# A change to a kernel

A Trainium2 kernel in raw Bass for eight cores. Each change is traced through the code before it is run; then its result is given, and at the end why.

## The inputs

From the reference program:

~~~python
D_MODEL = 1024
BATCH = 4
SEQ = 4096
DEPTH = 1
EPS = 1e-6
NEG = -1e30
CHUNK = 128
A_GROUPS = 4
A_WIDTH = D_MODEL
A_GROUP_W = A_WIDTH // A_GROUPS
B_PATTERNS = ((128, 1), (512, 4), (2048, 16))
B_NPAT = len(B_PATTERNS)
B_HEADS = 8
B_HEAD_DIM = 64
B_WIDTH = B_HEADS * B_HEAD_DIM
B_QKV = B_NPAT * 3 * B_WIDTH
N_IN = 3 * A_WIDTH + B_QKV + B_WIDTH + 2 * D_MODEL
def setup_inputs(seed: int = 0) -> dict:
    key = jax.random.key(seed)
    ks = jax.random.split(key, 12)
    f32 = jnp.float32
    x = jax.random.normal(ks[0], (BATCH, SEQ, D_MODEL), f32)
    norm_g = 1.0 + 0.02 * jax.random.normal(ks[1], (DEPTH, D_MODEL), f32)
    w_in = jax.random.normal(ks[2], (DEPTH, D_MODEL, N_IN), f32) * D_MODEL ** -0.5
    a_ws = jax.random.normal(ks[3], (DEPTH, A_GROUPS, CHUNK, CHUNK), f32) * CHUNK ** -0.5
    a_bs = 1.0 + 0.02 * jax.random.normal(ks[4], (DEPTH, A_GROUPS, CHUNK), f32)
    a_ln_g = 1.0 + 0.02 * jax.random.normal(ks[5], (DEPTH, A_WIDTH), f32)
    a_ln_b = 0.02 * jax.random.normal(ks[6], (DEPTH, A_WIDTH), f32)
    b_qn_g = 1.0 + 0.02 * jax.random.normal(ks[7], (DEPTH, B_NPAT, B_HEAD_DIM), f32)
    b_kn_g = 1.0 + 0.02 * jax.random.normal(ks[8], (DEPTH, B_NPAT, B_HEAD_DIM), f32)
    w_oa = jax.random.normal(ks[9], (DEPTH, A_WIDTH, D_MODEL), f32) * A_WIDTH ** -0.5
    w_ob = jax.random.normal(ks[10], (DEPTH, B_WIDTH, D_MODEL), f32) * B_WIDTH ** -0.5
    w_out = jax.random.normal(ks[11], (DEPTH, D_MODEL, D_MODEL), f32) * D_MODEL ** -0.5
    return {"x": x, "norm_g": norm_g, "w_in": w_in, "a_ws": a_ws, "a_bs": a_bs,
            "a_ln_g": a_ln_g, "a_ln_b": a_ln_b, "b_qn_g": b_qn_g, "b_kn_g": b_kn_g,
            "w_oa": w_oa, "w_ob": w_ob, "w_out": w_out}
~~~

## The kernel

This version passes the check below. Parts that the changes do not touch are left out, as marked.

~~~python
from dataclasses import dataclass, field
import numpy as np
import concourse.bass as bass
import concourse.mybir as mybir
from concourse.bass_utils import run_bass_kernel_spmd
F32 = mybir.dt.float32
BF16 = mybir.dt.bfloat16
ALU = mybir.AluOpType
AF = mybir.ActivationFunctionType
D = 1024
T = 2048
NCH = T // 128
# ... lines 13 to 15 left out
COL_U, COL_V, COL_G = 0, 1024, 2048
COL_QKV = 3072
COL_BG = 3072 + 4608
COL_GA = COL_BG + 512
COL_GB = COL_GA + 1024
C_MN, C_MH, C_TRIL, C_ID, C_BD, C_ONE = 0, 512, 1024, 1152, 1280, 1408
C_W = 1536
F_LNG, F_LNB, F_GQ, F_GK, F_EPS, F_EPS64, F_W = 0, 8, 16, 19, 22, 23, 24
# ... lines 24 to 31 stand in the diff
class Part:
    kind: str
    i: int = 0
    hp: int = 0
    p: int = 0
    step: int = 0
    g: int = 0
    n: int = 512
    t0: int = 0
    halo: bool = False
    is_k: bool = False
    slot: int = 0
    after: int = 0
    blocks: tuple = ()
    weights: tuple = ()
    source: str = ""
    rows: int = 8
    col: int = 0
    banks: list = field(default_factory=list)
class Order:
    def __init__(self):
        self.parts = []
        self.count = {}
        self.pend = []
        self.at = 0
        self.bank_queue = [(b, None) for b in range(8)]
        self.loads = []
        self.let_go = []
        self.step_w = {}
        self.fin_w = {}
# ... lines 62 to 66 left out
        self.own_at = {}
        self.halo_at = {}
# ... lines 69 to 74 stand in the diff
        return n
    def bank(self, part):
        assert self.bank_queue, part
        part.banks.append(self.bank_queue.pop(0))
    def release(self, bank, sem, value):
        self.bank_queue.append((bank[0], (sem, value)))
# ... lines 81 to 89 left out
    def flush(self, tag=None):
        keep = []
        for e in self.pend:
            if tag is None or e[2] == tag:
                e[1]()
# ... lines 95 to 118 stand in the diff
            n = self.number("p0a")
            pool = self.x_slots["halo" if halo else "own"]
            slot = pool.pop(0)
            pool.append(slot)
            part = Part("p0a", i=n, t0=ci, halo=halo, slot=slot, after=self.x_busy.get(slot, 0))
# ... lines 124 to 133 left out
    def qk(self, step, hp, p, is_k, halo, t0, n, col):
        box = {}
# ... lines 136 to 165 left out
    def att(self, step, hp, p, pair, lag):
# ... lines 167 to 176 left out
        def second():
# ... lines 178 to 184 left out
            self.release(part.banks[0], "acc_ok", m + 1)
        return lambda: self.submit(first, second, lag=lag, tag="att")
# ... lines 187 to 199 stand in the diff
        for s0 in range(0, nh, 512):
            n = min(512, nh - s0)
            tasks.append(self.qk(s, hp, p, True, True, T - nh + s0, n, s0 // d))
        for g in range(4):
            tasks.append(self.qk(s, hp, p, True, False, g * 512, 512, 128 + g * 512 // d))
# ... lines 205 to 208 left out
        for q0 in range(0, len(queries), 2):
            pair = queries[q0:q0 + 2]
            need = max(r * (nbo + 1) + cc + 1 for r, cc in pair) // 4
            while nv < len(vs) and nv <= need:
                rest.append(vs[nv])
                nv += 1
# ... lines 215 to 220 stand in the diff
            part = Part("fin1", i=k, hp=hp, g=g)
            self.uses(part, (self.fin_w[hp],), "bg_mm", k + 1)
            self.bank(part)
            self.parts.append(part)
            self.release(part.banks[0], "sg_ok", k + 1)
# ... lines 226 to 231 left out
        part = Part("a1", i=tc)
# ... lines 233 to 237 left out
        self.parts.append(Part(kind, i=i))
    def spatial(self, tc):
        part = Part("sp", i=tc)
# ... lines 241 to 248 left out
    def ug(self, j, g, loads):
        box = {}
# ... lines 251 to 259 left out
        def second():
            n = self.number("ug2")
            self.parts.append(Part("ug2", i=n, p=j, g=g, banks=list(box["ps"])))
            self.release(box["ps"][1], "m2_ok", n + 1)
        self.submit(first, second, lag=1)
    def mix(self, j, g, loads):
        box = {}
# ... lines 267 to 284 stand in the diff
        def first():
            part = Part("f1", i=tc)
            self.bank(part)
            self.bank(part)
            self.parts.append(part)
# ... lines 290 to 295 left out
def order_of_work():
    o = Order()
    own = [o.chunk(ci, False) for ci in range(NCH)]
    halo = [o.chunk(ci, True) for ci in range(NCH)]
# ... lines 300 to 309 stand in the diff
        halo[pend_halo.pop(0)]()
    pend_halo = list(range(11, -1, -1))
# ... lines 312 to 317 stand in the diff
        halo[pend_halo.pop(0)]()
    o.flush()
    o.lag_qk = 2
    q, now = o.step(0, 2, lag=5)
    for task in q:
        task()
# ... lines 324 to 329 stand in the diff
        for i, task in enumerate(now):
            task()
# ... lines 332 to 349 stand in the diff
                o.plain("a0_load", 0)
                while pend_fin:
                    pend_fin.pop(0)()
        now = after
    o.flush()
# ... lines 355 to 361 stand in the diff
            o.bank(p)
            o.release(p.banks[0], "wt_ok", 1)
# ... lines 364 to 387 left out
    for G in range(4):
        for k in range(4):
# ... lines 390 to 402 left out
            if G == 3:
                for _ in range(2):
                    j, g = early.pop(0)
                    o.ug(j, g, ug_loads[j])
                    done.add((j, g))
# ... lines 408 to 415 stand in the diff
        if j == 6:
            mix_load(0)
        for g in range(4):
            if (j, g) not in done:
                o.ug(j, g, ug_loads[j])
# ... lines 421 to 432 left out
class Memory:
# ... lines 434 to 438 left out
    def at(self, name, shape, dtype, off):
        size = int(np.prod(shape[1:])) * (2 if dtype == BF16 else 4)
        assert off % 32 == 0 and off + size <= self.TOP - self.BASE, (name, off, size)
        self.made += 1
        t = self.nc.alloc_sbuf_tensor_at(f"{name}_{self.made}", list(shape), dtype, offset=self.BASE + off)
        return t, off + (size + 31) // 32 * 32
    def ring(self, name, n, shape, dtype, off):
        out = []
        for i in range(n):
            t, off = self.at(f"{name}{i}", shape, dtype, off)
            out.append(t)
        return out, off
class Queue:
    def __init__(self, engine):
        self.engine = engine
        self.passed = {}
    def wait_ge(self, sem, value):
        if self.passed.get(id(sem), 0) < value:
            self.engine.wait_ge(sem, value)
            self.passed[id(sem)] = value
COMPUTE_SEMS = (
# ... lines 460 to 470 stand in the diff
    def __init__(self):
        self.nc = nc = bass.Bass("TRN2", target_bir_lowering=False)
        given = lambda name, shape: nc.dram_tensor(name, list(shape), F32, kind="ExternalInput").ap()
        self.xo = given("xo", (T, D))
        self.xh = given("xh", (T, D))
        self.w = {"w_in": given("w_in", (D, N_IN)), "w_oa": given("w_oa", (D, D)), "w_ob": given("w_ob", (512, D)),
                  "w_out": given("w_out", (D, D))}
        self.g_bc = given("g_bc", (128, D))
        self.aws = given("aws", (128, 4, 128))
        self.bsb = given("bsb", (128, 4, 128))
# ... lines 481 to 494 stand in the diff
        self.pool_program()
        self.tensor_program()
# ... lines 497 to 500 left out
    def semaphore(self, name):
        cm = self.nc.semaphore(name)
        s = cm.__enter__()
        self.held.append(cm)
        return s
    def place(self):
        m = Memory(self.nc)
        self.bank = [self.nc.alloc_psum_tensor(f"pb{i}", [128, 512], F32) for i in range(8)]
        self.cb, off = m.at("cbf", [128, C_W], BF16, 0)
        self.cft, off = m.at("cf", [128, F_W], F32, off)
        self.ybT, off = m.at("ybT", [128, 4, T], BF16, off)
        self.hTo, off = m.at("hTo", [128, 8, T], BF16, off)
        self.wr, off = m.ring("wr", NW, [128, 8, 128], BF16, off)
        base = off
        self.hTh, off = m.at("hTh", [128, 8, T], BF16, base)
        qk_base = off
        qT0, off = m.at("qT", [128, T], BF16, off)
        kT0, off = m.at("kT", [128, 2 * T], BF16, off)
        self.sq, off = m.ring("sq", NSQ, [128, 512], BF16, off)
        self.lr, off = m.ring("lr", NLR, [128, 512], F32, off)
        self.Vaug, off = m.at("Vaug", [128, 32, 2, 128], BF16, off)
        p0 = off
        self.gbc, off = m.at("gbc", [128, D], F32, off)
        self.xt, off = m.ring("xt", NXT, [128, D], F32, off)
        self.junk, off = m.at("junk", [128, D], BF16, off)
        self.hb, off = m.ring("hb", NHB, [128, D], BF16, off)
# ... lines 527 to 533 stand in the diff
        self.sg, _ = m.ring("sg", NSG, [128, 512], F32, sg)
        self.ty, off = m.ring("ty", NTY, [128, 512], F32, off)
        e_base = off
        self.E, off = m.ring("E", NE, [128, 2, 2, 2, 128], BF16, off)
# ... lines 538 to 543 stand in the diff
        self.cst, off = m.at("cst", [128, 8, 128], F32, off)
        self.awst, off = m.at("aws", [128, 4, 128], F32, qk_base)
        self.bsbt, off = m.at("bsb", [128, 4, 128], F32, off)
        self.wm, off = m.at("wm", [128, 4, 128], BF16, off)
        self.Wv, off = m.at("Wv", [128, 8, 1024], BF16, acc0)
        self.vg, _ = m.ring("vg", NVG, [128, 1024], F32, base)
        self.sT, a_tmp = m.at("sT", [128, 8, T], F32, base + 32768)
        self.vn, off = m.ring("vn", NVN, [128, 1024], BF16, off)
        self.sta, off = m.ring("sta", NSA, [128, 64], F32, off)
        assert off <= e_base and a_tmp <= acc0
        self.yaT, _ = m.at("yaT", [128, 8, T], BF16, base)
        self.gu, off = m.ring("gu", 2, [128, 512], F32, a_tmp)
        self.t2, off = m.ring("tg2", 2, [128, 512], F32, off)
        self.m2, off = m.ring("m2", 2, [128, 512], F32, off)
# ... lines 558 to 565 stand in the diff
        self.ot, off = m.ring("ot", 3, [128, D], F32, off)
        self.maskN = self.cb[:, C_MN:C_MN + 512]
# ... lines 568 to 576 left out
    def last_scores_on_buf(self, step):
        before = step - 1 if step < 3 else step - 2
        if step == 3:
            return 0
        return 2 * self.order.pairs_of_step.get(before, 0)
    def k_view(self, step, p):
        d = PATTERNS[p][1]
        return self.buf_of(step)[1][:, 0:d * (128 + T // d)].rearrange("p (r j) -> p r j", r=d)
# ... lines 585 to 591 stand in the diff
    def sync_program(self):
        nc, S, q = self.nc, self.sem, Queue(self.nc.sync)
        pairs = self.order.count["att1"]
        nc.sync.dma_start(out=self.cft[:], in_=self.cf).then_inc(S["cf_in"], 16)
        for part in self.order.parts:
            i = part.i
            if part.kind == "p0a":
                if part.after:
                    q.wait_ge(S["hb_ok"], part.after)
                src = self.xh if part.halo else self.xo
                nc.sync.dma_start(out=self.xt[part.slot][:], in_=src[part.t0 * 128:(part.t0 + 1) * 128, :]).then_inc(
                    self.x_in[part.slot], 16)
            elif part.kind == "a0_load":
# ... lines 605 to 610 stand in the diff
                    self.stored[i % 3], 16)
        for k in range(3):
            q.wait_ge(self.stored[k], 16 * len(range(k, NCH, 3)))
    def pool_program(self):
        nc, S, q, gp = self.nc, self.sem, Queue(self.nc.gpsimd), self.nc.gpsimd
        w3 = lambda name, c0, n: self.w[name].rearrange("(kc p) c -> p kc c", p=128)[:, :, c0:c0 + n]
        gp.dma_start(out=self.cb[:], in_=self.cbf).then_inc(S["cb_in"], 16)
# ... lines 618 to 626 stand in the diff
                q.wait_ge(S["yb_ok"], 12)
                for n in range(2):
                    gp.dma_start(out=self.Wv[:, :, n * 512:(n + 1) * 512], in_=w3("w_in", COL_V + n * 512, 512)).then_inc(
# ... lines 630 to 635 left out
            elif part.kind == "wout_load":
                q.wait_ge(S["ya_ok"], 32)
# ... lines 638 to 640 left out
            elif part.kind == "c2":
                q.wait_ge(S["ya_ok"], 32)
                q.wait_ge(S["m1_ok"], i + 1)
                q.wait_ge(S["mm_ok"], i + 1)
                gp.tensor_tensor(self.mT[:, part.p, part.g * 512:(part.g + 1) * 512], self.m1[i % 2][:], self.mm[i % 2][:],
                                 ALU.add).then_inc(S["mt_ok"], 1)
    def tensor_program(self):
        S, q, tn = self.sem, Queue(self.nc.tensor), self.nc.tensor
        o = self.order
        def own(bank):
            if bank[1] is not None:
                name, value = bank[1]
                q.wait_ge(S[name], value)
            return self.bank[bank[0]]
        for part in o.parts:
            kind, i = part.kind, part.i
            if kind == "p0b":
# ... lines 658 to 660 left out
                for kc in range(8):
                    ins = tn.transpose(tv[:, kc, :], self.hb[i % NHB][:, kc * 128:(kc + 1) * 128], self.ident)
                ins.then_inc(S["tp_mm"], 1)
            elif kind == "qk1":
                w, loaded, value = self.weight(part.weights[0])
                q.wait_ge(loaded, value)
                q.wait_ge(S["hT_ok"], self.chunks_in(part.halo, part.t0, part.t0 + part.n))
                ps = own(part.banks[0])
                src = self.hTh if part.halo else self.hTo
                for kc in range(8):
                    ins = tn.matmul(ps[:, 0:part.n], w[:, kc, :], src[:, kc, part.t0:part.t0 + part.n], start=(kc == 0),
# ... lines 672 to 678 left out
            elif kind == "v":
                w, loaded, value = self.weight(part.weights[0])
                q.wait_ge(loaded, value)
                ps = own(part.banks[0])
                d = PATTERNS[part.p][1]
                for bi, (r, cb) in enumerate(part.blocks):
# ... lines 685 to 687 left out
                    src = self.hTh if halo else self.hTo
                    for kc in range(8):
                        ins = tn.matmul(ps[:, bi * 128:(bi + 1) * 128], src[:, kc, ssl(first + r, 128, d)], w[:, kc, :],
                                        start=(kc == 0), stop=(kc == 7))
                ins.then_inc(S["v_mm"], 1)
            elif kind == "att1":
# ... lines 694 to 696 left out
                for bi, (r, cc) in enumerate(part.blocks):
                    for pc in range(2):
                        for h in range(2):
                            rows = slice(64 * h, 64 * h + 64)
                            k0, c0 = 128 * (cc + pc), (bi * 2 + pc) * 128
                            ins = tn.matmul(sb[h][:, c0:c0 + 128], kv[rows, r, k0:k0 + 128],
                                            qv[rows, r, 128 * cc:128 * cc + 128], start=True, stop=True)
                            if bi == 1 and pc == 1:
                                ins.then_inc(S["sc_mm"], 1)
            elif kind == "att2":
# ... lines 707 to 709 left out
                for bi, (r, cc) in enumerate(part.blocks):
                    q.wait_ge(S["mk_ok"], 2 * i + bi + 1)
                    for h in range(2):
                        for pc in range(2):
                            blk = r * (nbo + 1) + cc + pc
                            c0 = (bi * 2 + h) * 128
                            q.wait_ge(S["v_ok"], o.v_of_group[part.step, blk // 4])
# ... lines 717 to 730 stand in the diff
                for g in range(4):
                    ins = tn.transpose(tv[:, g, :], self.wm[:, g, :], self.ident)
                ins.then_inc(S["wt_mm"], 1)
            elif kind == "a0_2":
                q.wait_ge(S["wt_ok"], 1)
                ps = own(part.banks[0])
                for g in range(4):
                    ins = tn.matmul(ps[:, g * 128:(g + 1) * 128], self.ones_m, self.WT[:, g, :], start=True, stop=True)
                ins.then_inc(S["rowsum_mm"], 1)
            elif kind == "a1":
                for n in range(2):
                    q.wait_ge(S[f"wv_in{n}"], 16)
                    ps = own(part.banks[n])
                    for kc in range(8):
                        ins = tn.matmul(ps[:], self.hTo[:, kc, i * 128:(i + 1) * 128], self.Wv[:, kc, n * 512:(n + 1) * 512],
                                        start=(kc == 0), stop=(kc == 7))
                    ins.then_inc(S["vp_mm"], 1)
            elif kind == "sp":
                q.wait_ge(S["vn_ok"], i + 1)
                q.wait_ge(S["wt_ok"], 1)
                for jb in range(2):
                    ps = own(part.banks[jb])
                    for jj in range(4):
                        j = jb * 4 + jj
                        ins = tn.matmul(ps[:, jj * 128:(jj + 1) * 128], self.vn[i % NVN][:, j * 128:(j + 1) * 128],
                                        self.WT[:, j // 2, :], start=True, stop=True)
                    ins.then_inc(S["sp_mm"], 1)
            elif kind == "ug1":
                for n in range(2):
                    w, loaded, value = self.weight(part.weights[n])
                    q.wait_ge(loaded, value)
                    ps = own(part.banks[n])
                    for kc in range(8):
                        ins = tn.matmul(ps[:], w[:, kc, :], self.hTo[:, kc, part.g * 512:(part.g + 1) * 512], start=(kc == 0),
                                        stop=(kc == 7))
# ... lines 766 to 778 stand in the diff
                    ins.then_inc(S["c1_mm"], 1)
            elif kind == "f1":
                q.wait_ge(S["mt_ok"], 32)
                for n in range(2):
                    q.wait_ge(S[f"wo_in{n}"], 16)
                    ps = own(part.banks[n])
                    for kc in range(8):
                        ins = tn.matmul(ps[:], self.mT[:, kc, i * 128:(i + 1) * 128], self.wout[:, kc, n * 512:(n + 1) * 512],
                                        start=(kc == 0), stop=(kc == 7))
                    ins.then_inc(S["fo_mm"], 1)
    def scalar_program(self):
        nc, S, q, sc = self.nc, self.sem, Queue(self.nc.scalar), self.nc.scalar
        o = self.order
        n_qk, n_c1 = o.count["qk2"], o.count["c1"]
        x_use = [0] * (NXT + 2)
        sc.dma_start(out=self.gbc[:], in_=self.g_bc).then_inc(S["g_in"], 16)
        q.wait_ge(S["cf_in"], 16)
        for part in o.parts:
            kind, i = part.kind, part.i
            if kind == "p0a":
                x_use[part.slot] += 1
                q.wait_ge(self.x_in[part.slot], 16 * x_use[part.slot])
# ... lines 801 to 803 left out
                sc.activation(self.junk[:], xt[:], AF.Square, accum_out=st[:, 0:1]).then_inc(S["p0_ssq"], 1)
                q.wait_ge(S["p0_ssq"], i + 1)
                sc.activation(st[:, 1:2], st[:, 0:1], AF.Ln, bias=self.eps, scale=1.0 / D).then_inc(S["p0_ln"], 1)
                q.wait_ge(S["p0_ln"], i + 1)
                sc.activation(st[:, 2:3], st[:, 1:2], AF.Exp, scale=-0.5).then_inc(S["p0_rstd"], 1)
            elif kind == "qk1":
# ... lines 810 to 812 left out
                sc.activation(self.sq[i % NSQ][:, 0:part.n], self.bank[part.banks[0][0]][:, 0:part.n], AF.Square).then_inc(
                    S["sq_ok"], 1)
            elif kind == "qk2":
# ... lines 816 to 819 left out
                sc.activation(lr, self.bank[part.banks[1][0]][:, 0:part.n], AF.Ln, bias=self.eps64, scale=1.0).then_inc(
                    S["ln_ok"], 1)
                q.wait_ge(S["ln_ok"], i + 1)
                sc.activation(lr, lr, AF.Exp, scale=-0.5).then_inc(S["rs_ok"], 1)
            elif kind == "att1":
                if i >= NE:
                    q.wait_ge(S["pv_mm"], i + 1 - NE)
                for h in range(2):
                    q.wait_ge(S["sc_mm"], 2 * i + h + 1)
                    sc.activation(self.E[i % NE][:, h].rearrange("p b c q -> p (b c q)"), self.bank[part.banks[h][0]][:],
# ... lines 830 to 838 stand in the diff
                q.wait_ge(S["acc_ok"], o.pairs_of_step[3 * part.hp + 2])
                if i >= NTY:
                    q.wait_ge(S["yb_ok"], i + 1 - NTY)
                sc.activation(ty[0:64, :], acc[64:128, 0, tsl], AF.Ln).then_inc(S["ty_ln"], 1)
                sc.activation(ty[64:128, :], acc[0:64, 1, tsl], AF.Ln).then_inc(S["ty_ln"], 1)
                q.wait_ge(S["ty_ln"], 2 * i + 2)
                sc.activation(ty[:], ty[:], AF.Exp, scale=-1.0).then_inc(S["ty_ex"], 1)
# ... lines 846 to 853 left out
            elif kind == "ln":
                st = self.sta[i % NSA]
                q.wait_ge(S["ag_ok"], 4 * i + 4)
                sc.activation(st[:, 48:52], st[:, ssl(57, 4, 2)], AF.Ln, bias=self.eps, scale=1.0).then_inc(S["lnv_ok"], 1)
                q.wait_ge(S["lnv_ok"], i + 1)
                sc.activation(st[:, 52:56], st[:, 48:52], AF.Exp, scale=-0.5).then_inc(S["lnr_ok"], 1)
            elif kind == "ev":
                q.wait_ge(S["yb_ok"], 16)
                q.wait_ge(S["sp_mm"], 2 * i + 1)
                sc.activation(self.sT[:, 0:4, i * 128:(i + 1) * 128],
                              self.bank[part.banks[0][0]][:].rearrange("p (j i) -> p j i", j=4), AF.Copy).then_inc(S["s0_ok"], 1)
            elif kind == "ug1":
                if i >= 2:
                    q.wait_ge(S["ya_ok"], i - 1)
                q.wait_ge(S["ug_mm"], 2 * i + 1)
                sc.activation(self.gu[i % 2][:], self.bank[part.banks[0][0]][:], AF.Gelu_apprx_tanh).then_inc(S["gu_ok"], 1)
# ... lines 870 to 886 stand in the diff
    def vector_program(self):
        nc, S, q, ve = self.nc, self.sem, Queue(self.nc.vector), self.nc.vector
        o = self.order
        v_aug = list(self.Vaug[:].ap[0])
        cst_p = list(self.cst[:].ap[0])
        ve.memset(self.Vaug[:], 1.0).then_inc(S["va_set"], 1)
        q.wait_ge(S["cf_in"], 16)
        q.wait_ge(S["g_in"], 16)
        for part in o.parts:
            kind, i = part.kind, part.i
            if kind == "p0a":
                q.wait_ge(S["p0_rstd"], i + 1)
                if i >= NHB:
                    q.wait_ge(S["tp_mm"], i + 1 - NHB)
                ve.scalar_tensor_tensor(self.hb[i % NHB][:], self.xt[part.slot][:], self.st[i % NST][:, 2:3], self.gbc[:],
                                        ALU.mult, ALU.mult).then_inc(S["hb_ok"], 1)
            elif kind == "p0b":
                q.wait_ge(S["tp_mm"], i + 1)
                tv = self.bank[part.banks[0][0]][:].bitcast(BF16).rearrange("p (k t) -> p k t", k=8)
                dst = self.hTh if part.halo else self.hTo
                ve.tensor_copy(dst[:, :, part.t0 * 128:(part.t0 + 1) * 128], tv).then_inc(S["hT_ok"], 1)
            elif kind == "qk2":
# ... lines 909 to 912 left out
                if part.step == 3:
                    q.wait_ge(S["hb_ok"], 2 * NCH)
# ... lines 915 to 932 left out
            elif kind == "att1":
                q.wait_ge(S["ex_ok"], 2 * i + 2)
                q.wait_ge(S["cb_in"], 16)
                for bi, (r, cc) in enumerate(part.blocks):
                    mk = self.maskH if cc == 0 else self.maskN
                    ev = self.E[i % NE][:, :, bi].rearrange("p h c q -> p h (c q)")
                    ve.tensor_tensor(ev, ev, mk.rearrange("p (h x) -> p h x", h=2), ALU.mult).then_inc(S["mk_ok"], 1)
            elif kind == "att2":
# ... lines 941 to 947 left out
                if part.p == 0:
                    if part.hp >= 2:
                        q.wait_ge(S["yb_ok"], 4 * (part.hp - 1))
                    if part.hp == 1:
                        q.wait_ge(S["hb_ok"], 2 * NCH)
                    ve.tensor_copy(av, ov).then_inc(S["acc_ok"], 1)
                else:
                    q.wait_ge(S["acc_ok"], o.pairs_of_step[part.step - 1])
# ... lines 956 to 965 stand in the diff
                q.wait_ge(S["ty_ex"], i + 1)
                ve.tensor_tensor(ty[0:64, :], ty[0:64, :], acc[0:64, 0, tsl], ALU.mult).then_inc(S["ty_mul"], 1)
                ve.tensor_tensor(ty[64:128, :], ty[64:128, :], acc[64:128, 1, tsl], ALU.mult).then_inc(S["ty_mul"], 1)
                q.wait_ge(S["ty_mul"], 2 * i + 2)
                q.wait_ge(S["sg_ok"], i + 1)
                ve.scalar_tensor_tensor(self.ybT[:, part.hp, tsl], ty[:], 0.5, self.sg[i % NSG][:], ALU.mult, ALU.mult).then_inc(
                    S["yb_ok"], 1)
            elif kind == "a0_0":
                q.wait_ge(S["aws_in"], 16)
                for g in range(4):
                    ins = ve.tensor_tensor(self.wm[:, g, :], self.awst[:, g, :], self.trilW, ALU.mult)
                ins.then_inc(S["wm_ok"], 1)
            elif kind == "a0_1":
# ... lines 979 to 981 left out
                ve.tensor_copy(self.WT[:], tv[:, 0:4, :]).then_inc(S["wt_ok"], 1)
            elif kind == "a0_3":
                q.wait_ge(S["rowsum_mm"], 1)
                q.wait_ge(S["bsb_in"], 16)
                ps = self.bank[part.banks[0][0]]
                for j in range(8):
                    g = j // 2
                    ins = ve.scalar_tensor_tensor(self.cst[:, j, :], ps[:, g * 128:(g + 1) * 128],
                                                  self.cft[:, F_LNB + j:F_LNB + j + 1], self.bsbt[:, g, :], ALU.mult, ALU.add)
                ins.then_inc(S["cst_ok"], 1)
            elif kind == "a1":
                k, st = i % 4, self.sta[(i // 4) % NSA]
                q.wait_ge(S["yb_ok"], 16)
                for n in range(2):
                    q.wait_ge(S["vg_ok"], 2 * i + n + 1)
                    ve.bn_stats(st[:, 12 * k + 6 * n:12 * k + 6 * n + 6], self.vg[i % NVG][:, n * 512:(n + 1) * 512]).then_inc(
                        S["bn_ok"], 1)
                q.wait_ge(S["bn_ok"], 2 * i + 2)
                ve.bn_aggr(st[:, 56 + 2 * k:58 + 2 * k], st[:, 12 * k:12 * k + 12]).then_inc(S["ag_ok"], 1)
# ... lines 1001 to 1011 left out
            elif kind == "ug2":
# ... lines 1013 to 1019 left out
                ve.scalar_tensor_tensor(self.sa[i % 2][:].rearrange("p (a i) -> p a i", a=4),
                                        self.sT[:, j, tsl].rearrange("p (a i) -> p a i", a=4),
                                        self.cft[:, F_LNG + j:F_LNG + j + 1], bass.AP(self.cst, j * 128, [cst_p, [0, 4], [1, 128]]),
                                        ALU.mult, ALU.add).then_inc(S["sa_ok"], 1)
                pg = self.bank[part.banks[1][0]]
                q.wait_ge(S["t2_ok"], i + 1)
                ve.scalar_tensor_tensor(self.m2[i % 2][:], self.t2[i % 2][:], 1.0, pg[:], ALU.add, ALU.mult).then_inc(S["m2_ok"], 1)
                q.wait_ge(S["gm_ok"], i + 1)
                q.wait_ge(S["m2_ok"], i + 1)
                q.wait_ge(S["vn_ok"], NCH)
                ve.scalar_tensor_tensor(self.yaT[:, j, tsl], self.gu[i % 2][:], 0.5, self.m2[i % 2][:], ALU.mult,
                                        ALU.mult).then_inc(S["ya_ok"], 1)
# ... lines 1032 to 1044 stand in the diff
                if i >= 3:
                    q.wait_ge(self.stored[i % 3], 16 * (i // 3))
                for n in range(2):
                    q.wait_ge(S["fo_mm"], 2 * i + n + 1)
                    ve.scalar_tensor_tensor(self.ot[i % 3][:, n * 512:(n + 1) * 512], self.bank[part.banks[n][0]][:], 0.5,
                                            self.xf[i % 3][:, n * 512:(n + 1) * 512], ALU.mult, ALU.add).then_inc(S["ot_ok"], 1)
# ... lines 1051 to 1091 left out
    for core in range(8):
# ... lines 1093 to 1100 left out
    for core in range(8):
# ... lines 1102 to 1104 left out
~~~

## The check

Each version is built for the chip and then run in the instruction-level simulator with its race detector on. The run must end, and the outputs must be finite and agree with the reference within bounds. A version can fail by a data race, a semaphore race, a deadlock, NaN or inf, wrong values, a read of memory that it has not written, or a refusal by the build. The simulator fills memory that was never written with NaN and refuses most reads of bytes that still belong to an earlier tile.

## Change 1, to the kernel above

~~~diff
--- before.py
+++ after.py
@@ -24,8 +24,9 @@
 NW = 8
 NXT, NHB, NST = 4, 4, 3
 NSQ, NLR, NE = 4, 3, 4
-NTG, NSG, NTY = 2, 4, 2
+NSG, NTY = 4, 2
 NVG, NVN, NSA = 8, 6, 3
+FILL_EARLY, FILL, FILL_TURN = 0.25, 0.33, 1.0
 def ssl(start, n, step):
     return slice(start, start + (n - 1) * step + 1, step)
 @dataclass
@@ -69,6 +70,10 @@
         self.x_slots = {"own": list(range(NXT + 2)), "halo": list(range(NXT))}
         self.x_busy = {}
         self.lag_qk = 1
+        self.turn = -1
+        self.n_dense = 0
+        self.fills = 0
+        self.credit = 0.0
     def number(self, kind):
         n = self.count.get(kind, 0)
         self.count[kind] = n + 1
@@ -95,24 +100,34 @@
             else:
                 keep.append(e)
         self.pend = keep
-    def load(self, source, col, rows=8):
+    def load(self, source, col, slot, rows=8):
         k = len(self.loads)
-        self.loads.append((source, col, rows))
+        mine = [i for i, at in enumerate(self.loads) if at[0] == slot]
+        self.loads.append((slot, len(mine) + 1))
         self.let_go.append(None)
-        self.parts.append(Part("w_load", i=k, source=source, col=col, rows=rows, slot=k % NW))
+        self.parts.append(Part("w_load", i=k, source=source, col=col, rows=rows, slot=slot, after=mine[-1] if mine else -1))
         return k
+    def in_turn(self, source, col, rows=8):
+        self.turn += 1
+        return self.load(source, col, self.turn % NW, rows)
+    def dense(self, col):
+        self.n_dense += 1
+        return self.load("w_in", col, 6 + self.n_dense % 2)
     def uses(self, part, loads, sem, value):
         part.weights = loads
         for k in loads:
             self.let_go[k] = (sem, value)
-    def weights_of(self, hp, p):
-        if (hp, p) not in self.step_w:
+    def weights_of(self, s, q_and_k=True, v=True):
+        if s < 12:
+            hp, p = s // 3, s % 3
             c = COL_QKV + p * 1536 + hp * 128
-            self.step_w[hp, p] = (self.load("w_in", c), self.load("w_in", c + 512), self.load("w_in", c + 1024))
-        return self.step_w[hp, p]
+            have = self.step_w.setdefault((hp, p), [None, None, None])
+            for n in ((0, 1) if q_and_k else ()) + ((2,) if v else ()):
+                if have[n] is None:
+                    have[n] = self.load("w_in", c + 512 * n, 2 * n + s % 2)
     def gate_weights(self, hp):
         if hp not in self.fin_w:
-            self.fin_w[hp] = self.load("w_in", COL_BG + hp * 128)
+            self.fin_w[hp] = self.load("w_in", COL_BG + hp * 128, NW)
         return self.fin_w[hp]
     def chunk(self, ci, halo):
         def first():
@@ -187,13 +202,11 @@
     def step(self, hp, p, prefetch=True, lag=3):
         tasks, rest = [], []
         s = hp * 3 + p
-        if p == 2:
-            self.gate_weights(hp)
         d = PATTERNS[p][1]
         nbo = NCH // d
-        self.weights_of(hp, p)
-        if s + 1 < 12 and prefetch:
-            self.weights_of((s + 1) // 3, (s + 1) % 3)
+        self.weights_of(s)
+        if prefetch:
+            self.weights_of(s + 1, v=s < 3)
         for g in range(4):
             tasks.append(self.qk(s, hp, p, False, False, g * 512, 512, g * 512 // d))
         nh = 128 * d
@@ -215,6 +228,19 @@
             rest.append(self.att(s, hp, p, pair, lag))
         rest += vs[nv:]
         return tasks, rest
+    def fill(self, share):
+        self.credit += share
+        while self.credit >= 1 and self.fills < 64:
+            self.credit -= 1
+            k = self.fills
+            self.fills += 1
+            if k % 4 == 0:
+                self.fill_w = self.dense(COL_GA + k // 4 * 128)
+            part = Part("fill", i=k, p=k // 4, g=k % 4)
+            self.uses(part, (self.fill_w,), "gp_mm", k + 1)
+            self.bank(part)
+            self.parts.append(part)
+            self.release(part.banks[0], "gp_act" if k % 2 else "gp_dve", k // 2 + 1)
     def gate(self, hp, g):
         def first():
             k = self.number("fin1")
@@ -267,18 +293,16 @@
         def first():
             n = self.number("c1")
             part = Part("c1", i=n, p=j, g=g)
-            self.uses(part, loads, "c1_mm", 4 * n + 4)
-            for _ in range(4):
+            self.uses(part, loads, "c1_mm", 2 * n + 2)
+            for _ in range(2):
                 self.bank(part)
             self.parts.append(part)
             box["ps"] = part.banks
-            self.release(part.banks[0], "ta_ok", n + 1)
-            self.release(part.banks[1], "tb_ok", n + 1)
         def second():
             n = self.number("c2")
             self.parts.append(Part("c2", i=n, p=j, g=g, banks=list(box["ps"])))
-            self.release(box["ps"][2], "m1_ok", n + 1)
-            self.release(box["ps"][3], "mm_ok", n + 1)
+            self.release(box["ps"][0], "m1_ok", n + 1)
+            self.release(box["ps"][1], "mm_ok", n + 1)
         self.submit(first, second, lag=1)
     def last(self, tc):
         box = {}
@@ -300,10 +324,11 @@
     q, rest = o.step(0, 0, prefetch=False)
     for task in (own[0:8] + [q[0]] + own[8:12] + [q[1]] + own[12:16] + [q[2], halo[15], halo[14], q[3]]):
         task()
-    o.weights_of(0, 1)
+    o.weights_of(1)
     pend_halo = [13, 12]
     for i, task in enumerate(q[4:] + rest):
         task()
+        o.fill(FILL_EARLY)
         if i % 4 == 3 and pend_halo:
             halo[pend_halo.pop(0)]()
     while pend_halo:
@@ -312,6 +337,7 @@
     q, rest = o.step(0, 1)
     for i, task in enumerate(q + rest):
         task()
+        o.fill(FILL_EARLY)
         if i % 2 == 1 and pend_halo:
             halo[pend_halo.pop(0)]()
     while pend_halo:
@@ -324,6 +350,8 @@
     pend_fin = []
     for n in range(2, 12):
         hp, p = n // 3, n % 3
+        if p == 2:
+            o.gate_weights(hp)
         nq, after = o.step((n + 1) // 3, (n + 1) % 3, lag=5 if n + 2 < 12 else 3) if n + 1 < 12 else ([], [])
         o.flush(tag="qk")
         qi = 0
@@ -332,18 +360,22 @@
             if qi < len(nq):
                 nq[qi]()
                 qi += 1
+            o.fill(FILL)
             if i % 3 == 2 and pend_fin:
                 pend_fin.pop(0)()
         for task in nq[qi:]:
             task()
         while pend_fin:
             pend_fin.pop(0)()
+        o.weights_of(n + 2, q_and_k=False)
         if n == 9:
             o.plain("wv_load", 0)
         if p == 2:
             for g in range(4):
                 o.gate(hp, g)()
+            o.fill(FILL_TURN)
             o.flush(tag="att")
+            o.fill(FILL_TURN if hp < 3 else 64)
             pend_fin = [o.merge(hp, g) for g in range(4)]
             if hp == 3:
                 o.flush()
@@ -355,7 +387,7 @@
     ug_loads = {}
     def ug_load(j):
         if j < 8 and j not in ug_loads:
-            ug_loads[j] = (o.load("w_in", COL_U + j * 128), o.load("w_in", COL_G + j * 128))
+            ug_loads[j] = (o.in_turn("w_in", COL_U + j * 128), o.in_turn("w_in", COL_G + j * 128))
     def a0(part):
         p = Part(f"a0_{part}")
         if part == 1:
@@ -408,8 +440,7 @@
     mix_loads = {}
     def mix_load(j):
         if j < 8 and j not in mix_loads:
-            mix_loads[j] = (o.load("w_in", COL_GA + j * 128), o.load("w_in", COL_GB + j * 128),
-                            o.load("w_oa", j * 128), o.load("w_ob", j * 128, rows=4))
+            mix_loads[j] = (o.in_turn("w_oa", j * 128), o.in_turn("w_ob", j * 128, rows=4))
     ug_load(0)
     for j in range(8):
         ug_load(j + 1)
@@ -460,11 +491,11 @@
     "p0_ssq", "p0_ln", "p0_rstd", "hb_ok", "tp_mm", "hT_ok",
     "qk_mm", "sq_ok", "ss_mm", "ln_ok", "rs_ok", "qk_ok",
     "va_set", "v_mm", "v_ok", "sc_mm", "ex_ok", "mk_ok", "pv_mm", "acc_ok",
-    "bg_mm", "tg_ok", "sg_ok", "ty_ln", "ty_ex", "ty_mul", "yb_ok",
+    "bg_mm", "tg_ok", "gp_mm", "gp_act", "gp_dve", "sg_ok", "ty_ln", "ty_ex", "ty_mul", "yb_ok",
     "wm_ok", "wt_mm", "wt_ok", "rowsum_mm", "cst_ok",
     "vp_mm", "vg_ok", "bn_ok", "ag_ok", "lnv_ok", "lnr_ok", "vn_ok", "sp_mm", "s0_ok", "s1_ok",
     "ug_mm", "gu_ok", "t2_ok", "sa_ok", "gm_ok", "m2_ok", "ya_ok",
-    "c1_mm", "ta_ok", "tb_ok", "m1_ok", "mm_ok", "mt_ok", "fo_mm", "ot_ok",
+    "c1_mm", "th_ok", "m1_ok", "mm_ok", "mt_ok", "fo_mm", "ot_ok",
 )
 DMA_SEMS = ("cf_in", "cb_in", "g_in", "wv_in0", "wv_in1", "aws_in", "bsb_in", "wo_in0", "wo_in1")
 class Program:
@@ -481,14 +512,17 @@
         self.cbf = given("cbf", (128, C_W))
         self.cf = given("cf", (128, F_W))
         self.out = nc.dram_tensor("out", [T, D], F32, kind="ExternalOutput").ap()
+        self.gates = nc.dram_tensor("gates", [2, 8, 4, 128, 512], F32, kind="Internal").ap()
         self.order = order_of_work()
         self.held = []
         self.sem = {}
         for name in COMPUTE_SEMS + DMA_SEMS:
             self.sem[name] = self.semaphore(name)
-        self.w_in = [self.semaphore(f"w_in{i}") for i in range(NW)]
+        self.w_in = [self.semaphore(f"w_in{i}") for i in range(NW + 1)]
         self.x_in = [self.semaphore(f"x_in{i}") for i in range(NXT + 2)]
         self.xf_in = [self.semaphore(f"xf_in{i}") for i in range(3)]
+        self.g_out = [self.semaphore(f"g_out{i}") for i in range(2)]
+        self.g_back = [self.semaphore(f"g_back{i}") for i in range(4)]
         self.stored = [self.semaphore(f"stored{i}") for i in range(3)]
         self.place()
         self.sync_program()
@@ -527,7 +561,7 @@
         self.st, off = m.ring("st", NST, [128, 4], F32, off)
         acc0 = off
         acc_a, off = m.at("acc", [128, 2, T], F32, off)
-        self.tg, off = m.ring("tg", NTG, [128, 512], F32, off)
+        self.gs, off = m.ring("gs", 2, [128, 512], F32, off)
         sg = off
         xtx, off = m.ring("xtx", 2, [128, D], F32, sg)
         self.xt = self.xt + xtx
@@ -538,6 +572,9 @@
         qT1, off = m.at("qT1", [128, T], BF16, p0)
         kT1, off = m.at("kT1", [128, 2 * T], BF16, off)
         acc_b, off = m.at("acc1", [128, 2, T], F32, off)
+        late, off = m.at("wr_late", [128, 8, 128], BF16, off)
+        assert off <= acc0
+        self.wr = self.wr + [late]
         self.qk_bufs = ((qT0, kT0), (qT1, kT1))
         self.accs = (acc_a, acc_b)
         self.WT, off = m.at("WT", [128, 4, 128], BF16, e_base)
@@ -558,8 +595,7 @@
         self.sa, off = m.ring("sa2", 2, [128, 512], F32, off)
         self.mT, off = m.at("mT", [128, 8, T], BF16, base + 32768)
         self.wout, off = m.at("wout", [128, 8, 1024], BF16, off)
-        self.ta, off = m.ring("ta", 2, [128, 512], F32, off)
-        self.tb, off = m.ring("tbb", 2, [128, 512], F32, off)
+        self.gl, off = m.ring("gl", 4, [128, 2, 512], F32, base + 65536)
         self.m1, off = m.ring("m1", 2, [128, 512], F32, off)
         self.mm, off = m.ring("m2c", 2, [128, 512], F32, off)
         self.xf, off = m.ring("xf", 3, [128, D], F32, base)
@@ -585,7 +621,8 @@
     def q_view(self, step, p):
         return self.buf_of(step)[0][:].rearrange("p (r j) -> p r j", r=PATTERNS[p][1])
     def weight(self, k):
-        return self.wr[k % NW], self.w_in[k % NW], 16 * (k // NW + 1)
+        slot, nth = self.order.loads[k]
+        return self.wr[slot], self.w_in[slot], 16 * nth
     def chunks_in(self, halo, t0, t1):
         at = self.order.halo_at if halo else self.order.own_at
         return max(at[ci] for ci in range(t0 // 128, (t1 - 1) // 128 + 1))
@@ -605,6 +642,19 @@
                 q.wait_ge(S["sc_mm"], 2 * pairs)
                 nc.sync.dma_start(out=self.awst[:], in_=self.aws).then_inc(S["aws_in"], 16)
                 nc.sync.dma_start(out=self.bsbt[:], in_=self.bsb).then_inc(S["bsb_in"], 16)
+            elif part.kind == "fill":
+                q.wait_ge(S["gp_act" if i % 2 else "gp_dve"], i // 2 + 1)
+                nc.sync.dma_start(out=self.gates[part.p // 8, part.p % 8, part.g], in_=self.gs[i % 2][:]).then_inc(
+                    self.g_out[i % 2], 16)
+            elif part.kind == "c1":
+                for n in range(2):
+                    q.wait_ge(self.g_out[n], 16 * 32)
+                q.wait_ge(S["ya_ok"], 32)
+                if i >= 4:
+                    q.wait_ge(S["m1_ok"], i - 3)
+                    q.wait_ge(S["mm_ok"], i - 3)
+                nc.sync.dma_start(out=self.gl[i % 4][:], in_=self.gates[:, part.p, part.g].rearrange("w p c -> p w c")).then_inc(
+                    self.g_back[i % 4], 16)
             elif part.kind == "f2":
                 q.wait_ge(S["ot_ok"], 2 * i + 2)
                 nc.sync.dma_start(out=self.out[i * 128:(i + 1) * 128, :], in_=self.ot[i % 3][:]).then_inc(
@@ -618,9 +668,11 @@
         for part in self.order.parts:
             i = part.i
             if part.kind == "w_load":
-                if i >= NW:
-                    name, value = self.order.let_go[i - NW]
+                if part.after >= 0:
+                    name, value = self.order.let_go[part.after]
                     q.wait_ge(S[name], value)
+                elif part.slot == NW:
+                    q.wait_ge(S["tp_mm"], 2 * NCH)
                 gp.dma_start(out=self.wr[part.slot][:, 0:part.rows, :], in_=w3(part.source, part.col, 128)).then_inc(
                     self.w_in[part.slot], 16)
             elif part.kind == "wv_load":
@@ -717,14 +769,14 @@
                             ins = tn.matmul(po[:, c0:c0 + 128], self.Vaug[:, blk, h, :], E[:, h, bi, pc, :], start=(pc == 0),
                                             stop=(pc == 1))
                 ins.then_inc(S["pv_mm"], 1)
-            elif kind == "fin1":
+            elif kind == "fin1" or kind == "fill":
                 w, loaded, value = self.weight(part.weights[0])
                 q.wait_ge(loaded, value)
                 ps = own(part.banks[0])
                 for kc in range(8):
                     ins = tn.matmul(ps[:], w[:, kc, :], self.hTo[:, kc, part.g * 512:(part.g + 1) * 512], start=(kc == 0),
                                     stop=(kc == 7))
-                ins.then_inc(S["bg_mm"], 1)
+                ins.then_inc(S["bg_mm" if kind == "fin1" else "gp_mm"], 1)
             elif kind == "a0_1":
                 q.wait_ge(S["wm_ok"], 1)
                 tv = own(part.banks[0])[:].bitcast(BF16).rearrange("p (k t) -> p k t", k=8)
@@ -766,13 +818,11 @@
                     ins.then_inc(S["ug_mm"], 1)
             elif kind == "c1":
                 tsl = slice(part.g * 512, (part.g + 1) * 512)
-                for n, (src, rows) in enumerate(((self.hTo, 8), (self.hTo, 8), (self.yaT, 8), (self.ybT, 4))):
+                q.wait_ge(S["ya_ok"], 32)
+                q.wait_ge(S["yb_ok"], 16)
+                for n, (src, rows) in enumerate(((self.yaT, 8), (self.ybT, 4))):
                     w, loaded, value = self.weight(part.weights[n])
                     q.wait_ge(loaded, value)
-                    if n == 2:
-                        q.wait_ge(S["ya_ok"], 32)
-                    if n == 3:
-                        q.wait_ge(S["yb_ok"], 16)
                     ps = own(part.banks[n])
                     for kc in range(rows):
                         ins = tn.matmul(ps[:], w[:, kc, :], src[:, kc, tsl], start=(kc == 0), stop=(kc == rows - 1))
@@ -830,9 +880,14 @@
                                   AF.Exp, scale=8.0).then_inc(S["ex_ok"], 1)
             elif kind == "fin1":
                 q.wait_ge(S["bg_mm"], i + 1)
-                if i >= NTG:
-                    q.wait_ge(S["sg_ok"], i + 1 - NTG)
-                sc.activation(self.tg[i % NTG][:], self.bank[part.banks[0][0]][:], AF.Tanh, scale=0.5).then_inc(S["tg_ok"], 1)
+                if i >= NSG:
+                    q.wait_ge(S["yb_ok"], i + 1 - NSG)
+                sc.activation(self.sg[i % NSG][:], self.bank[part.banks[0][0]][:], AF.Tanh, scale=0.5).then_inc(S["tg_ok"], 1)
+            elif kind == "fill" and i % 2 == 1:
+                q.wait_ge(S["gp_mm"], i + 1)
+                if i >= 2:
+                    q.wait_ge(self.g_out[1], 16 * (i // 2))
+                sc.activation(self.gs[1][:], self.bank[part.banks[0][0]][:], AF.Copy).then_inc(S["gp_act"], 1)
             elif kind == "fin2":
                 acc, tsl = self.accs[part.hp % 2], slice(part.g * 512, (part.g + 1) * 512)
                 ty = self.ty[i % NTY]
@@ -870,17 +925,10 @@
                 q.wait_ge(S["ug_mm"], 2 * i + 2)
                 sc.activation(self.t2[i % 2][:], self.bank[part.banks[1][0]][:], AF.Tanh, scale=0.5).then_inc(S["t2_ok"], 1)
             elif kind == "c1":
-                q.wait_ge(S["ya_ok"], 32)
-                if i >= 2:
-                    q.wait_ge(S["m1_ok"], i - 1)
-                q.wait_ge(S["c1_mm"], 4 * i + 1)
-                sc.activation(self.ta[i % 2][:], self.bank[part.banks[0][0]][:], AF.Tanh, scale=0.5).then_inc(S["ta_ok"], 1)
-                if i >= 2:
-                    q.wait_ge(S["mm_ok"], i - 1)
-                q.wait_ge(S["c1_mm"], 4 * i + 2)
-                sc.activation(self.tb[i % 2][:], self.bank[part.banks[1][0]][:], AF.Tanh, scale=0.5).then_inc(S["tb_ok"], 1)
+                q.wait_ge(self.g_back[i % 4], 16 * (i // 4 + 1))
+                sc.activation(self.gl[i % 4][:], self.gl[i % 4][:], AF.Tanh, scale=0.5).then_inc(S["th_ok"], 1)
             elif kind == "f1":
-                q.wait_ge(S["c1_mm"], 4 * n_c1)
+                q.wait_ge(S["c1_mm"], 2 * n_c1)
                 if i >= 3:
                     q.wait_ge(S["ot_ok"], 2 * (i - 2))
                 sc.dma_start(out=self.xf[i % 3][:], in_=self.xo[i * 128:(i + 1) * 128, :]).then_inc(self.xf_in[i % 3], 16)
@@ -956,10 +1004,13 @@
                     ve.tensor_tensor(av, ov, av, ALU.add).then_inc(S["acc_ok"], 1)
             elif kind == "fin1":
                 q.wait_ge(S["tg_ok"], i + 1)
-                if i >= NSG:
-                    q.wait_ge(S["yb_ok"], i + 1 - NSG)
-                ve.scalar_tensor_tensor(self.sg[i % NSG][:], self.tg[i % NTG][:], 1.0, self.bank[part.banks[0][0]][:], ALU.add,
+                ve.scalar_tensor_tensor(self.sg[i % NSG][:], self.sg[i % NSG][:], 1.0, self.bank[part.banks[0][0]][:], ALU.add,
                                         ALU.mult).then_inc(S["sg_ok"], 1)
+            elif kind == "fill" and i % 2 == 0:
+                q.wait_ge(S["gp_mm"], i + 1)
+                if i >= 2:
+                    q.wait_ge(self.g_out[0], 16 * (i // 2))
+                ve.tensor_copy(self.gs[0][:], self.bank[part.banks[0][0]][:]).then_inc(S["gp_dve"], 1)
             elif kind == "fin2":
                 acc, tsl = self.accs[part.hp % 2], slice(part.g * 512, (part.g + 1) * 512)
                 ty = self.ty[i % NTY]
@@ -1032,13 +1083,12 @@
             elif kind == "c2":
                 if i >= 2:
                     q.wait_ge(S["mt_ok"], i - 1)
-                q.wait_ge(S["ta_ok"], i + 1)
-                q.wait_ge(S["c1_mm"], 4 * i + 3)
-                ve.scalar_tensor_tensor(self.m1[i % 2][:], self.ta[i % 2][:], 1.0, self.bank[part.banks[2][0]][:], ALU.add,
+                q.wait_ge(S["th_ok"], i + 1)
+                q.wait_ge(S["c1_mm"], 2 * i + 1)
+                ve.scalar_tensor_tensor(self.m1[i % 2][:], self.gl[i % 4][:, 0, :], 1.0, self.bank[part.banks[0][0]][:], ALU.add,
                                         ALU.mult).then_inc(S["m1_ok"], 1)
-                q.wait_ge(S["tb_ok"], i + 1)
-                q.wait_ge(S["c1_mm"], 4 * i + 4)
-                ve.scalar_tensor_tensor(self.mm[i % 2][:], self.tb[i % 2][:], 1.0, self.bank[part.banks[3][0]][:], ALU.add,
+                q.wait_ge(S["c1_mm"], 2 * i + 2)
+                ve.scalar_tensor_tensor(self.mm[i % 2][:], self.gl[i % 4][:, 1, :], 1.0, self.bank[part.banks[1][0]][:], ALU.add,
                                         ALU.mult).then_inc(S["mm_ok"], 1)
             elif kind == "f2":
                 q.wait_ge(self.xf_in[i % 3], 16 * (i // 3 + 1))
~~~

### Trace

1. The diff, hunk by hunk.
   - Constants: `NTG` goes; `FILL_EARLY`, `FILL` and `FILL_TURN` come.
   - `Order`: new counters. `load` takes an explicit slot, and `after` names the previous load in that slot. `weights_of` uses slots 0 to 5, `dense` 6 and 7, and the gate weights slot 8.
   - `step`: prefetch split into q/k and v.
   - `fill`: 64 gate matmul parts, each with one bank, `gp_mm`, `gp_act` and `gp_dve`.
   - `mix`: two banks and two weights instead of four.
   - `order_of_work`: fill calls, `in_turn` loads, two mix loads per j.
   - Semaphores: `gp_*`, `th_ok`, `g_out[2]`, `g_back[4]`, `w_in[8]`; `ta_ok` and `tb_ok` go. New DRAM tensor `gates`.
   - SBUF: `gs` replaces `tg`; `wr_late` sits after `acc1`; `gl` at `base + 65536` replaces `ta`/`tb`.
   - Programs: sync stores the gates and loads them back; pool uses `after`; tensor runs fill and a shorter c1; scalar does tanh into `sg`, odd fills and tanh on `gl`; vector does even fills and c2 from `gl`.

2. Weight slots. Can a w_load on the pool queue wait for a later part? `weights_of(s + 1, v=s < 3)` puts q and k in slots `(s + 1) % 2` and `2 + (s + 1) % 2`.
   - First trips: step 0 takes 0, 2, 4, and step 1 takes 1, 3, 5, with `after` -1.
   - Middle trip, n = 3: step 4 is created and q/k of step 5 load, with step 3's as predecessors; those qk tasks ran during n = 2. The v weights of step 5 load at the end of n = 3, after step 3's v tasks.
   - Last trips: `weights_of(12)` and `weights_of(13)` do nothing, because of `if s < 12`.
   - `weight(k)` returns `16 * nth`, the count of loads in that slot, matching one increment of 16 per load.
   The slot traffic runs forward only. The unprinted lines of `qk` and `v` that consume `step_w` cannot be checked.

3. `wr_late`. From p0: gbc 4096, xt 16384, junk 2048 and hb 8192 end at p0+30720; st adds 3 × 32, so acc0 = p0+30816. On the other side qT1 4096 + kT1 8192 + acc1 16384 = 28672, and late ends at 30720. The assert `off <= acc0` holds by 96 bytes. Late covers exactly hb[3]. Its first load waits `S["tp_mm"], 2 * NCH` = 32, which is all transposes, and hb[3] has no later reader. Later gate loads wait on `bg_mm` through `let_go`. sT covers it later, but only after `yb_ok` 16. The overlap is closed.

4. `gs` and the fill chain. Fill 0 goes to vector and gs[0], fill 1 to scalar and gs[1].
   - Sync waits `gp_dve` 1 for fill 0, then stores with `g_out[0]` += 16.
   - Fill 2 waits `g_out[0]` ≥ 16 before rewriting gs[0].
   - Fill 62 waits 16 × 31 = 496.
   One store per buffer is in flight, so no two DMAs share a count; the Trainium skill's "DMA: Bandwidth & Descriptors" warns against that sharing. Only one engine reads each fill bank, and the next owner waits `gp_dve` or `gp_act` at `k // 2 + 1`.
   Does a fill read hTo before it exists? The first fill follows q[3], whose qk1 on the same tensor queue waits `hT_ok` for chunks 12 to 15. Vector produced the earlier own chunks first, provided `submit` emits `first` at once (its lines are left out).
   Sync, vector and tensor depend only on earlier parts here.

5. `sg` written by scalar. sg aliases xtx, so are the xtx reads over? Vector reads x slots 4 and 5 in p0a. fin1 waits `bg_mm`, whose matmul on the tensor queue follows all transposes of those chunks, and they need their hb. Reuse waits `yb_ok` ≥ i − 3, and fin2 is the last reader. Vector updates in place after `tg_ok`, with PSUM as its only PSUM tensor input. Nothing is open there.

6. c1 banks and counts. `c1_mm` gains 2 per part, `let_go` uses 2n+2, vector waits 2i+1 and 2i+2, and f1 waits `2 * n_c1` = 64. Banks are released on `m1_ok` and `mm_ok`, which vector raises after its read. m1 reuse is still held by `mt_ok` i − 1. These agree.

7. gates back into `gl`. Sync waits `g_out[n]` ≥ 16 × 32 = 512, the full 32 stores each, so DRAM is complete. gl[i % 4] reload waits `m1_ok`/`mm_ok` ≥ i − 3, meaning c2 of i − 4 has read it. Scalar waits `g_back[i % 4]` at 16(i//4+1), one DMA in flight per slot; the in-place tanh raises `th_ok`. Within the ring the order is complete.

8. Where `gl` lies. `self.mT` is [128, 8, 2048] BF16 at base+32768: 8 × 2048 × 2 = 32768 bytes, ending at base+65536. `self.wout, off = m.at("wout", [128, 8, 1024], BF16, off)` therefore takes base+65536 to base+81920, since 8 × 1024 × 2 = 16384. The next line is `self.gl, off = m.ring("gl", 4, [128, 2, 512], F32, base + 65536)`: each slot is 4096 bytes and four make 16384, again base+65536 to base+81920. gl covers wout byte for byte. Before, `ta` began at `off`, beyond wout. `Memory.at` asserts only alignment and the top, so the build does not object.

9. Are the two users kept apart in time? The pool's `wout_load` prints one wait, `q.wait_ge(S["ya_ok"], 32)`; lines 638 to 640 then have room for little beyond a two-part DMA raising `wo_in0` and `wo_in1`. Sync's first gl load waits `ya_ok` 32 too, plus `g_out`. Neither waits for the other: no gl access waits on `wo_in`, and no printed wout wait names `th_ok`, `m1_ok` or `mm_ok`. Only a `wout_load` placed after the last c2 on the pool queue would be safe, through c2's waits on `m1_ok` and `mm_ok` 32. Its place in the order is in lines left out. Its own `ya_ok` 32 wait would be redundant behind a c2, which already waits for it, so the load appears to stand before the mixing. There the pool's DMA write of wout and sync's DMA writes of gl, then scalar's tanh and vector's reads, touch the same bytes with no order.

10. Remaining places: m1, mm after gl lie at base+81920 to base+90112, inside old sT, whose readers ended by `ya_ok` 32. xf at base stays behind `c1_mm` 64.

11. Forecast. The slot, fill, sg and count changes all close. The open fault is gl on top of wout. With both DMAs released by `ya_ok` 32 from different queues, the race detector should meet unordered writes before f1 could show wrong values. The remaining doubt is the unprinted position of `wout_load`.

Verdict before the run: it fails with a data race (chance of passing: 9 in 100).

### Result

The version failed with a data race.

~~~text
RaceCondition: Single-core race (core 0)
WRITE(wout_90_132) without proper synchronization with prior op WRITE(gl0_91_133) that updates g_back0 to 16, but this WRITE only waited on g_back0 >= 0. Both are SDMA packets (numbered per (queue, engine) ring, over the whole run, in the order their producers registered them): prior is packets on HWDGE queue of SP (qSPDynamicHW) engines 0,1,2,3,4,5,6,7,8,9,10,11,12,13,14,15 (#99 on engine 0); current is packets on SWDGE queue 0 (qPoolDynamic) engines 0,1,2,3,4,5,6,7,8,9,10,11,12,13,14,15 (#77 on engine 0): different DMA queues, and nothing but a waited semaphore orders packets across queues.  [cut]
Prior Instruction I-340 :  SP DMACopy out=[dt.float32@gl0_91_133_set:[[1024, 128], [512, 2], [1, 512]]] in=[dt.float32@gates_set:[[512, 128], [2097152, 2], [1, 512]]] queue=qSPDynamicHW mode=Copy oob_is_err=True cce_op=AluOpType.bypass single_packet=False ant_dge_precooked=True  update:S[g_back0]+=16
Current Instruction I-697 :  PL DMACopy out=[dt.bfloat16@wout_90_132_set:[[8192, 128], [1024, 8], [1, 512]]] in=[dt.float32@w_out_set:[[1024, 128], [131072, 8], [1, 512]]] queue=qPoolDynamic mode=Copy oob_is_err=True cce_op=AluOpType.bypass single_packet=False ant_dge_precooked=False  update:S[wo_in0]+=16
~~~

## Trying a fix

Steps 8 and 9 found it. The pool's `wout` load (I-697, raising `wo_in0`) writes bytes that the SP load of `gl0` (I-340, `g_back0` to 16) wrote, because both start at base+65536. Placing `gl` at `off` separates them. The message is cut after its queue clause.

~~~diff
--- before.py
+++ after.py
@@ -596,5 +596,5 @@
         self.mT, off = m.at("mT", [128, 8, T], BF16, base + 32768)
         self.wout, off = m.at("wout", [128, 8, 1024], BF16, off)
-        self.gl, off = m.ring("gl", 4, [128, 2, 512], F32, base + 65536)
+        self.gl, off = m.ring("gl", 4, [128, 2, 512], F32, off)
         self.m1, off = m.ring("m1", 2, [128, 512], F32, off)
         self.mm, off = m.ring("m2c", 2, [128, 512], F32, off)
~~~

`gl` now takes base+81920 to base+98304, the end of `sT`; its loads wait for `ya_ok` 32. `m1` and `mm` end at base+106496, over `gu`, `t2` and the start of `Wv`. Vector reaches them only through `th_ok`, `g_back` and `ya_ok` 32, after those uses. `sa` at base+110592 stays clear, and no count changes. The remaining risk is a later fault hidden by the stop. Chance of passing: 91 in 100.

The patched version passed the check.

In the patched version `gl` no longer meets `wout`, and the check found no fault behind the race; it was not run on a chip. The patch cures the fault by moving addresses: it adds no wait and gives up no part of the change, only 16384 bytes per partition that `gl` no longer shares with `wout`. The printed lines show no other place to mend.

## Why change 1 failed

The deciding rule, in the message and in the Trainium skill's "DMA: Bandwidth & Descriptors", is that only a waited completion semaphore orders DMAs on different queues. Before the change, `ta` began at the running `off`, past the weights.

A chip would be harmed: both DMAs write the same bytes, so gate values and output weights can overwrite each other.

The trace in hindsight. The forecast was right, and for the real cause. Steps 8 and 9 decided it.

Step 9 is also right that "Only a `wout_load` placed after the last c2 on the pool queue would be safe": there every c2 has finished with `gl`. A load completed before the gates, with a wait for it, would avoid the race, but the gates would still overwrite the weights.

Step 3 is false in one phrase, "sT covers it later". By the printed sizes `p0` is `base + 71680`, so `wr_late` runs from `base + 100352` to `base + 102400`, while `sT` ends at `base + 98304`. The next tensor on those bytes is `gu[1]`, in the ring that starts at `a_tmp`. Scalar writes it after a wait on `ug_mm`, which the tensor queue raises, as it does `bg_mm` for the gate matmuls that read `wr_late`. The slip does not touch the verdict.

Step 9 also guessed the place of `wout_load`, which is in left-out lines; the message settles that the two writes are unordered. Step 4 rested on `submit`, also left out.

To carry over. When a change replaces a running `off` by a fixed offset in an aliased SBUF map, add up in bytes where the preceding tensor ends, and, if the ranges meet, check that a chain of waits separates the two users and that the earlier contents are no longer needed when the later user writes.
